# A change to a kernel

A Trainium2 kernel in raw Bass. Each change is traced through the code before it is run; then its result is given, and at the end why.

## The inputs

From the reference program:

~~~python
D_MODEL = 1024
BATCH = 1
SEQ = 128
DEPTH = 2
DEC_BATCH = 1
DEC_SEQ = 256
PAST_LEN = 128
GRID_W = 64
N_EVEN = (DEPTH + 1) // 2
N_ODD = DEPTH // 2
EPS = 1e-6
GN_EPS = 64e-5
ROPE_BASE = 10000.0
Q_BLOCK = 128
H_A = 4
DK_A = 64
DV_A = 128
ALPHA_RANK = 16
GATE_NORM = 16.0
CHUNK = 64
H_B = 8
N_B = 64
W_LORA = 64
A_LORA = 64
G_LORA = 128
H_C = 8
Q_RANK = 256
KV_RANK = 128
NOPE_C = 64
ROPE_C = 32
DV_C = 64
H_D = 4
DH_D = 64
DV_D = 128
N_EXPERTS = 16
N_GROUPS = 4
EXPERTS_PER_GROUP = N_EXPERTS // N_GROUPS
TOP_K = 2
D_FF_EXPERT = 512
MIX_WIDTH = H_A * DV_A + H_B * N_B
EVEN_SPLITS = (H_A * DK_A, H_A * DK_A, H_A * DV_A, H_A * DV_A, 2 * ALPHA_RANK,
               H_B * N_B, H_B * N_B, H_B * N_B, 2 * W_LORA, 2 * A_LORA, G_LORA)
ODD_SPLITS = (Q_RANK, KV_RANK, ROPE_C, H_D * 2 * DH_D, H_D * 2 * DH_D, H_D * DV_D)
EVEN_COLS = sum(EVEN_SPLITS)
ODD_COLS = sum(ODD_SPLITS)
kernel_name = 'hybrid_diffusion_prefix_trunk_step'
~~~

The reference program's inputs, by name, type and shape:

~~~text
x_prompt: float32 [1, 128, 1024]
x_sample: float32 [1, 256, 1024]
state_gla: float32 [1, 1, 2, 4, 64, 128]
state_rwkv: float32 [1, 1, 2, 8, 64, 64]
cache_mla_ckv: float32 [1, 1, 128, 128]
cache_mla_krope: float32 [1, 1, 128, 32]
cache_diff_k: float32 [1, 1, 4, 2, 128, 64]
cache_diff_v: float32 [1, 1, 4, 128, 128]
c: float32 [1, 1024]
c_ctx: float32 [1024]
norm_g: float32 [2, 2, 1024]
w_mod: float32 [2, 1024, 6144]
b_mod: float32 [2, 6144]
ev_w_in: float32 [1, 1024, 3488]
gla_a_up: float32 [1, 2, 16, 256]
gla_a_b: float32 [1, 2, 256]
gla_o_g: float32 [1, 128]
rw_w0: float32 [1, 2, 512]
rw_w2: float32 [1, 2, 64, 512]
rw_a0: float32 [1, 2, 512]
rw_a2: float32 [1, 2, 64, 512]
rw_g2: float32 [1, 128, 512]
rw_kk: float32 [1, 512]
rw_ka: float32 [1, 512]
rw_rk: float32 [1, 8, 64]
rw_gn_g: float32 [1, 512]
rw_gn_b: float32 [1, 512]
ev_w_out: float32 [1, 1024, 1024]
od_w_in: float32 [1, 1024, 1952]
mla_qa_g: float32 [1, 256]
mla_q_up: float32 [1, 256, 768]
mla_kva_g: float32 [1, 128]
mla_kv_up: float32 [1, 128, 1024]
mla_qn_g: float32 [1, 96]
mla_kn_g: float32 [1, 96]
diff_qn_g: float32 [1, 64]
diff_kn_g: float32 [1, 64]
diff_lam: float32 [1, 4, 64]
diff_subln_g: float32 [1, 128]
od_w_out: float32 [1, 1024, 1024]
moe_w_router: float32 [1024, 16]
moe_b_router: float32 [16]
moe_w_gate: float32 [2, 16, 1024, 512]
moe_w_up: float32 [2, 16, 1024, 512]
moe_w_down: float32 [2, 16, 512, 1024]
~~~

## The kernel

This version passes the check below. Parts that the changes do not touch are left out, as marked.

~~~python
import math
from contextlib import ExitStack
import concourse.bass as bass
from concourse import mybir
F32 = mybir.dt.float32
I32 = mybir.dt.int32
ALU = mybir.AluOpType
ACT = mybir.ActivationFunctionType
AX = mybir.AxisListType
P = 128
D = 1024
KD = D // P
TILES = 3
NTOK = TILES * P
CH = 64
EPS = 1e-6
GN_EPS = 64e-5
NE = 16
FF = 512
KF = FF // P
# ... lines 21 to 38 left out
GRP = 32
SETS = 3
CAP = SETS * GRP
# ... lines 42 to 46 left out
FS = 384
YS = 768
FULL = 6
SMALL = 2 * GRP
# ... lines 51 to 53 left out
NX = 9
ROWS = XROW + NX * CAP
# ... lines 56 to 78 left out
def build(nc, io, known):
    seen = {}
    count = {"pe": 0, "act": 0, "dve": 0, "pool": 0}
    with ExitStack() as ctx:
        def sb(name, cols, rows=P):
            return ctx.enter_context(nc.sbuf_tensor(name, [rows, cols], F32))
        sems = {}
        def sem(name):
            if name not in sems:
                sems[name] = ctx.enter_context(nc.semaphore(name))
            return sems[name]
# ... lines 90 to 96 left out
        def when(*name):
            engine, value = known.get(name, ("pe", 1)) if known is not None else ("pe", 1)
            if known and name not in known:
                raise KeyError(name)
            return sem(engine), value
# ... lines 102 to 109 left out
        PB = ctx.enter_context(nc.psum_tensor("PB", [P, 8, 512], F32))
# ... lines 111 to 127 left out
        Yd = nc.dram_tensor("expert_out", (ROWS, D), F32, kind="Internal").ap()
# ... lines 129 to 136 left out
        slot_dn = [ring[:, s * CHUNK:(s + 1) * CHUNK].rearrange("p (k n) -> p k n", k=KF) for s in range(SLOTS)]
        gatev = gate[:, :].rearrange("p (c s d) -> p c s d", c=2, s=2)
        mrow = gate[:, 0:D].rearrange("p (b n) -> p b n", b=2)
        scTv = scT[:, :].rearrange("p (k c) -> p k c", c=32)
        zeros = gate[:, D:2 * D]
# ... lines 142 to 144 left out
        def carve(at):
            pos = [at]
# ... lines 147 to 179 left out
        rw_gains = gate[:, 3 * D:4 * D]
        g2w = gate[:, 2 * D:2 * D + 512]
        sums = gate[:, 2 * D + 512:3 * D]
# ... lines 183 to 186 left out
        BIAS = [(33, 65), (64, 34)]
# ... lines 188 to 195 left out
        sqb = arena[:, 22352:22352 + D]
# ... lines 197 to 219 left out
        sq2 = take(2 * D).rearrange("p (b n) -> p b n", b=2)
# ... lines 221 to 229 left out
        PLACE_OF = {u: n % 2 for n, u in enumerate(TURNED)}
# ... lines 231 to 239 left out
        MOD_PAIRS = {p: mods_units[u] for p, u in zip((10, 12, 14, 16, 18), (17, 21, 25, 33, 37))}
        take = carve(0)
        slots_x = take(3 * CHUNK)
        xb = take(2 * D).rearrange("p (b d) -> p b d", b=2)
# ... lines 244 to 246 left out
        hid = take(2 * FS).rearrange("p (b n) -> p b n", b=2)
        hidT = take(2 * KF * CAP).rearrange("p (b n) -> p b n", b=2)
        yb = take(2 * YS).rearrange("p (b d) -> p b d", b=2)
# ... lines 250 to 252 left out
        yg = slots_x[:, 0:6 * D].rearrange("p (c d) -> p c d", c=6)
        htok = take(TILES * D).rearrange("p (t d) -> p t d", t=TILES)
        at_row = take(6 * CAP).rearrange("p (j n) -> p j n", j=6)
        at_block = take(6 * (NE + NX)).rearrange("p (j n) -> p j n", j=6)
        hot = take(2 * TILES * CAP).rearrange("p (e t n) -> p e t n", e=2, t=TILES)
        RING_OF = {4: 0, 5: 1, 2: 2}
        wplace = [ring[:, RING_OF[s] * CHUNK:(RING_OF[s] + 1) * CHUNK] if s in RING_OF else
# ... lines 260 to 267 stand in the diff
            return hT[:, FF * k:FF * k + FF] if k < 6 else gate[:, FF * (k - 6):FF * (k - 5)]
        def M(name):
            a, w = _M[name]
            return cmoe[:, a:a + w]
        def R(rows, name, lo=0, n=None):
            s, w = _R[name]
            return rows[:, s + lo:s + (w if n is None else lo + n)]
# ... lines 275 to 277 left out
        mods_chunk = {n: [ln] for n, ln in enumerate(mods_ein)}
        mods_gap = [(1, 1), (1, 2), (1, 3)]
        stream = [("mod", (0, n), ("modr", 0, n)) for n in range(EARLY_MODS)]
        for g in range(2):
            for n in range(7):
                stream += [("mix", MIX_EIN + n, ("ein", g, n))]
                if g:
                    stream += [("mod", ln, ("modr", *ln)) for ln in mods_chunk.get(n - 1, ())]
            stream += [("mod", ln, ("modr", *ln)) for at, ln in mods_unit.items() if at[0] == g]
        stream += [("mix", MIX_EOUT + n, ("outp", 0, n)) for n in range(2)]
        first, three = len(stream), EARLY_MODS + 7
        stream += [("mod", ln, ("modr", *ln)) for ln in mods_gap]
        stream += [("mix", MIX_OIN + n, ("oin", n)) for n in range(4)]
        stream += [("mod", ln, ("modr", *ln)) for ln in mods_units.values()]
# ... lines 292 to 295 left out
        lone = [i for i, (kind, ln, name) in enumerate(stream) if kind == "mod" and ln in mods_ein]
# ... lines 297 to 302 left out
        def steps(tag):
            return {n: sem(f"{tag}_{n}") for n in (
                "xT_p", "xT_a", "xT_v", "ga", "gu", "silu", "hid", "hT_p", "hT_v", "dn", "y_a", "y_v")}
        def loop(S, base, stride, land, land_base, rows, stores):
            return dict(S=S, base=base, k=stride, land=land, land_base=land_base, rows=rows, stores=stores)
        def steps_of(L, step, i, c):
            v = L["base"] + c + 1 + EARLY
            return L["S"][step], (v if i is None else i * L["k"] + v)
# ... lines 311 to 319 stand in the diff
            return CAP if c % 2 == 0 and LEAD <= c < LEAD + 2 * FULL else SMALL
        w_place = [sem(f"expert_w_landed{s}") for s in range(6)]
        blk = steps("blk")
        x_land = [sem(f"x_landed{b}") for b in range(2)]
        y_st = [sem(f"y_stored{b}") for b in range(2)]
        base_loop, extra_loop = [], []
        for l in range(2):
# ... lines 327 to 336 stand in the diff
        def _(sp):
            owner = [None] * SLOTS
            def load(kind, src, name):
                s = where[name]
                if owner[s] is not None:
# ... lines 342 to 347 left out
            def weights(l, m, e, place, landed):
                sp.dma_start(wplace[place], io["w_moe"][l][m][bass.ds(e, 1)].rearrange("e p n -> (e p) n")).then_inc(landed, 16)
            def early(l, m, e, place):
                weights(l, m, e, place, w_place[place])
            def gate_w(L, l, i, c, b, e):
                sp.wait_ge(*steps_of(L, "ga", i, c - 2))
                weights(l, 0, e, PLACE[b][0], w_place[PLACE[b][0]])
            def up_w(L, l, i, c, b, e):
                sp.wait_ge(*steps_of(L, "gu", i, c - 2))
                weights(l, 1, e, PLACE[b][1], w_place[PLACE[b][1]])
            def down_w(L, l, i, c, b, e):
                sp.wait_ge(*steps_of(L, "dn", i, c - 2))
                weights(l, 2, e, PLACE[b][2], w_place[PLACE[b][2]])
            def expert(at):
                return nc.sync.value_load(xtab[0:1, at], min_val=0, max_val=NE - 1)
            def experts(l):
                L = base_loop[l]
                def slots_free(*slots):
                    for m in slots:
                        if owner[m] is not None:
# ... lines 368 to 386 left out
                up = io["w_moe"][l][1][LEADERS[2]]
# ... lines 388 to 392 left out
                e3, e4 = expert(slice(3, 4)), expert(slice(4, 5))
# ... lines 394 to 399 left out
                sp.wait_ge(*steps_of(L, "dn", None, 0))
                early(l, 0, e4, 4)
                with sp.Fori(1, half - 2) as i:
                    es = [expert(bass.ds(i * 2 + n, 1)) for n in (1, 2, 3, 4)]
                    for n in range(2):
                        up_w(L, l, i, 2 + n, n, es[n + 1])
                        down_w(L, l, i, 1 + n, 1 - n, es[n])
                        gate_w(L, l, i, 3 + n, 1 - n, es[n + 2])
                e13, e14, e15 = [expert(slice(n, n + 1)) for n in range(NE - 3, NE)]
                up_w(L, l, None, NE - 2, 0, e14)
                down_w(L, l, None, NE - 3, 1, e13)
# ... lines 411 to 417 stand in the diff
                    sp.wait_ge(*steps_of(L, "gu", None, NE - 1))
                    sp.wait_ge(*steps_of(L, "dn", None, NE - 1))
                    with sp.Fori(0, NX) as i:
                        e = nc.sync.value_load(xtab[0:1, bass.ds(i + NE, 1)], min_val=0, max_val=NE - 1)
                        for m in range(3):
                            sp.wait_ge(*steps_of(X, ("ga", "gu", "dn")[m], i, -1))
                            weights(l, m, e, PLACE[0][m], X["land"][0][m])
                    sp.wait_ge(*steps_of(X, "gu", None, NX - 1))
                    sp.wait_ge(*steps_of(X, "dn", None, NX - 1))
                if l:
                    sp.wait_ge(*when("y_all", l))
                    return
                for n, item in enumerate(stream[first:first + len(mods_gap)]):
# ... lines 431 to 444 left out
            for item in stream[first + len(mods_gap):]:
# ... lines 446 to 452 left out
        def _(pool):
# ... lines 454 to 475 left out
            def level_blocks(g, n, q, v, lvl):
                w = (g, n, q)
                bab = G4[:, 2 * q:2 * q + 2, :].rearrange("p b (j n) -> p b j n", j=2)[:, :, :, 0:64]
                m4 = slice(4 * q, 4 * q + 4)
# ... lines 480 to 537 left out
            def experts(l):
# ... lines 539 to 541 left out
                L = base_loop[l]
                def gather(b, cap, col, landed):
                    pool.indirect_dma_start(xb[0:cap, b, :], None, Hd,
                                            bass.IndirectOffsetOnAxis(ap=tab[0:cap, col:col + 1], axis=0),
# ... lines 546 to 549 left out
                for c in range(2, NE):
                    if c >= 4:
                        pool.wait_ge(*steps_of(L, "xT_p", None, c - 2))
                    gather(c % 2, cap_of(c), RANK[c], x_land[c % 2])
                n_extra = nc.gpsimd.value_load(xtab[0:1, 31:32], min_val=0, max_val=NX)
                with pool.If(n_extra > 0):
                    X = extra_loop[l]
                    pool.wait_ge(*steps_of(L, "xT_p", None, NE - 2))
# ... lines 558 to 564 stand in the diff
                            yg[:, 3 * ch + t, :], None, Yd,
                            bass.IndirectOffsetOnAxis(ap=rows_i[:, 3 * ch + t:3 * ch + t + 1], axis=0))\
                            .then_inc(sem(f"combined{t}"), 16)
            experts(0)
            meet(pool, "pool", "moe0")
# ... lines 570 to 589 left out
        def _(pe):
            reader = [None] * 8
            def claim(b, *name):
                if reader[b] is not None:
# ... lines 594 to 602 left out
            def mod_rows(l, n, h, bank):
                w = slot[where[("modr", l, n)]]
                if h == 0:
                    chunk_landed("modr", l, n)
                    claim(bank, "mrow", l, n)
                for j in range(4):
                    ins = mm(PB[32 * j:32 * j + 32, bank, :], scTv[:, 4 * h + j, :], w[:, 4 * h + j, :], h == 0, h == 1)
                if h == 1:
                    ins.then_inc(*tick("pe", "modr", l, n))
            def mod_columns(l, n, bank, b):
                pe.wait_ge(*when("mrow", l, n))
                claim(bank, "modT", l, n)
                for j in range(4):
                    ins = tp(PB[:, bank, 128 * j:128 * j + 128], mrow[:, b, 128 * j:128 * j + 128])
                ins.then_inc(*tick("pe", "modp", l, n))
# ... lines 618 to 789 left out
            def prep(g, n, part, banks):
# ... lines 791 to 793 left out
                if part == 0:
# ... lines 795 to 798 left out
                    for m, bank in enumerate(banks):
                        row = BIAS[d][m]
# ... lines 801 to 852 left out
            def masked(h, a, ar):
                at = 256 * (h // 2 % 2) + 128 * a + 64 * ar
                return G4[:, 2 * (h // 4) + h % 2, at:at + 64]
            def levels(g, n, last):
# ... lines 857 to 881 left out
                for v in range(1, 6):
                    for q in range(2):
                        pe.wait_ge(*when("X", g, n, q, v - 1))
# ... lines 885 to 942 left out
            def chain(g, n, step):
# ... lines 944 to 950 left out
                else:
                    pe.wait_ge(*when("S", g, n, 0))
# ... lines 953 to 995 left out
            def table(l):
                pe.wait_ge(*when("blocks", l))
                claim(3, "table", l)
                for j in range(6):
                    ins = mm(PB[0:CAP, 3, 0:NE + NX], at_row[:, j, :], at_block[:, j, :], j == 0, j == 5)
                ins.then_inc(*tick("pe", "table_p", l))
            def rows_pick(L, l, c):
# ... lines 1003 to 1012 left out
                ins.then_inc(L["S"]["xT_p"], 1)
            def rows_T(L, i, c, b):
# ... lines 1015 to 1017 left out
                pe.wait_ge(*steps_of(L, "hT_v", i, c - L["k"]))
                for k in range(KD):
                    ins = tp(PB[:, k // 4, CAP * (k % 4):CAP * (k % 4) + CAP], xb[0:CAP, b, 128 * k:128 * k + 128], CAP)
                ins.then_inc(L["S"]["xT_p"], 1)
            def strips(bank, stat, cap, w, lo, hi, start, stop):
                rows = [stat[:, GRP * s:GRP * s + GRP] for s in range(cap // GRP)]
                n = lo.stop - lo.start
                for s, r in enumerate(rows):
                    mm(PB[GRP * s:GRP * s + GRP, bank, 0:n], r, w[:, lo], start, stop)
                for s, r in enumerate(rows):
                    if cap == CAP:
                        ins = mm(PB[CAP:P, bank, 128 * s:128 * s + 128], r, w[:, hi], start and s == 0, stop, skip_group_check=True)
                    else:
                        ins = mm(PB[cap + GRP * s:cap + GRP * s + GRP, bank, 0:n], r, w[:, hi], start, stop)
                return ins
            def gate_up(L, i, c, b, cap, places=None):
                pe.wait_ge(*steps_of(L, "xT_a", i, c))
                pe.wait_ge(*steps_of(L, "xT_v", i, c))
                pe.wait_ge(*steps_of(L, "silu", i, c - L["k"]))
                first = FS if cap == CAP else FF // 2
                for m in range(2):
                    if m:
                        pe.wait_ge(*steps_of(L, "hid", i, c - L["k"]))
                    place = (places or PLACE[b])[m]
                    if place == 6:
                        pe.wait_ge(sem("seventh_landed"), 32 * (L["base"] // NE) + 32)
                    elif places:
                        pe.wait_ge(w_place[place], 16 * LOADS[place] * (L["base"] // NE) + 16)
                    else:
                        pe.wait_ge(*loads_of(L, L["land"][b][m], L["land_base"][b][m], i, c))
                    for k in range(KD):
                        ins = strips(2 + 2 * m + b, xT[:, b, CAP * k:CAP * k + cap], cap, weight_rows(place, k, FF),
                                     slice(0, first), slice(first, FF), k == 0, k == KD - 1)
                    ins.then_inc(L["S"][("ga", "gu")[m]], 1)
            def hidden_T(L, i, c, b, cap, ahead):
                pe.wait_ge(*steps_of(L, "hid", i, c))
                pe.wait_ge(*steps_of(L, "xT_a", i, c + ahead))
                if cap == CAP:
                    for k in range(SETS):
                        tp(PB[:, 0, CAP * k:CAP * k + CAP], hid[0:CAP, b, 128 * k:128 * k + 128], CAP)
                    for s in range(SETS):
                        ins = nc.tensor.transpose(PB[:, 0, FS - CAP + GRP * s:FS - CAP + GRP * s + GRP],
                                                  hid[CAP:P, b, 128 * s:128 * s + 128], ident[CAP:P, CAP:P])
                else:
                    for k in range(2):
                        ins = tp(PB[:, 0, 128 * k:128 * k + 128], hid[:, b, 128 * k:128 * k + 128])
                ins.then_inc(L["S"]["hT_p"], 1)
            def down(L, i, c, b, cap, place=None):
                pe.wait_ge(*steps_of(L, "hT_v", i, c))
                pe.wait_ge(*steps_of(L, "y_a", i, c - 1))
                pe.wait_ge(*steps_of(L, "y_v", i, c - 1))
                if place is None:
                    place = PLACE[b][2]
                    pe.wait_ge(*loads_of(L, L["land"][b][2], L["land_base"][b][2], i, c))
                else:
                    pe.wait_ge(w_place[place], 16 * LOADS[place] * (L["base"] // NE) + 16)
                for h in range(2):
                    lo, hi = (slice(FS * h, FS * h + FS), slice(YS + 128 * h, YS + 128 * h + 128)) if cap == CAP else \
                        (slice(256 * h, 256 * h + 256), slice(512 + 256 * h, 768 + 256 * h))
                    for k in range(KF):
# ... lines 1078 to 1083 stand in the diff
                    for b in banks:
                        if reader[b] is not None:
                            pe.wait_ge(*when(*reader[b]))
                        reader[b] = None
                def pair(i, caps, at=0):
                    for n in (1, 2):
                        c = at + n
                        lead = i is None and at == 0 and n == 1
                        rows_T(L, i, c + 1, (n + 1) % 2)
                        down(L, i, c - 1, (n - 1) % 2, caps[n - 1], FIRST[0][2] if lead else None)
                        hidden_T(L, i, c, n % 2, caps[n], 1)
# ... lines 1095 to 1098 left out
                gate_up(L, None, 0, 0, SMALL, FIRST[0])
                rows_pick(L, l, 1)
                banks_free(3, 5, 6, 7)
                hidden_T(L, None, 0, 0, SMALL, 1)
                gate_up(L, None, 1, 1, SMALL, FIRST[1])
                pair(None, [cap_of(n) for n in range(4)])
# ... lines 1105 to 1113 stand in the diff
                    for step in ("hT_v", "y_a", "y_v"):
                        pe.wait_ge(*steps_of(L, step, None, NE - 1))
                    with pe.Fori(0, NX) as i:
                        rows_T(X, i, 0, 0)
                        gate_up(X, i, 0, 0, CAP)
                        hidden_T(X, i, 0, 0, CAP, 0)
                        down(X, i, 0, 0, CAP)
                if l == 0:
# ... lines 1122 to 1130 stand in the diff
                    pe.wait_ge(*when("ocn", t))
                    claim(4 + t % 2, "cqT", t)
                    for k in range(2):
                        tp(PB[:, 4 + t % 2, 128 * k:128 * k + 128], O[:, t, OCQ + 128 * k:OCQ + 128 * k + 128])
                    ins = tp(PB[:, 4 + t % 2, 256:384], O[:, t, OCKV:OCKV + 128])
# ... lines 1136 to 1166 left out
            def attend():
# ... lines 1168 to 1223 left out
                def mod4(b):
                    for h in range(2):
                        mod_rows(*mods_units[4 * b + 1], h, 5)
# ... lines 1227 to 1229 left out
                for b in range(4):
# ... lines 1231 to 1236 left out
                    if b < 3:
                        mod_columns(*mods_units[4 * b + 1], 4, 0)
                    if b < 2:
                        mod4(b + 1)
                for p in PAIRS_AT:
# ... lines 1242 to 1250 left out
                    if p in MOD_PAIRS:
                        for h in range(2):
                            mod_rows(*MOD_PAIRS[p], h, 5)
# ... lines 1254 to 1268 left out
            for g, tiles in enumerate(((0,), (1, 2))):
# ... lines 1270 to 1272 left out
                def ahead(n):
# ... lines 1274 to 1312 left out
                for n in range(len(units[g])):
                    last = n + 1 == len(units[g])
# ... lines 1315 to 1323 left out
                if g == 0:
                    even_gate(0, 0, 7, "omix", 0, 0)
                    pe.wait_ge(*when("S", g, n, 1))
# ... lines 1327 to 1344 left out
        def _(act):
# ... lines 1346 to 1469 left out
            def mod_row(l, n, bank, b):
                act.wait_ge(*when("modr", l, n))
                fn(mrow[:, b, :], PB[:, bank, :], ACT.Copy, "mrow", l, n)
            def gla_rates(g, i):
# ... lines 1474 to 1478 left out
                fn(zab[:, i, :], zab[:, i, :], ACT.Ln, "ln", g, i, bias=1.0)
# ... lines 1480 to 1486 left out
            def totals(g, n):
# ... lines 1488 to 1491 left out
                if n:
                    act.wait_ge(*when("S", g, n - 1, 1))
                fn(small[:, 32:40], PB[:, 1, 16:24], ACT.Exp, "e_wc", g, n, scale=-RW / 2, bias=C("bias", 6, 1))
            def gla_turn(g, n):
# ... lines 1496 to 1498 left out
                for c in range(2):
                    for e in range(2):
                        fn(GT[64 * c:64 * c + 64, :, e:4:2, :],
                           PB[64 * e:64 * e + 64, 7, :].rearrange("p (a j c n) -> p c a j n", a=2, j=2, c=2)[:, c, :, :, :],
                           ACT.Copy, *(("GT", g, n) if c and e else ()))
# ... lines 1504 to 1523 left out
            def turns(g, n):
                for j in (0, 2):
                    act.wait_ge(*when("tT", g, n, j))
                    fn(TT[:, j, :, :].rearrange("p a n -> p (a n)"), PB[:, TURN[j], :], ACT.Copy, "TT", g, n, j)
            def set_of(ap, q):
                return ap[:, 4 * q:4 * q + 4, :].rearrange("p h n -> p (h n)")
            def levels(g, n, last):
                totals(g, n)
                for v in range(1, 6):
                    for q in range(2):
                        act.wait_ge(*when("t1", g, n, q, v))
                        fn(set_of(T18, q), PB[:, q, 0:256], ACT.Copy, "T1", g, n, q, v)
                    if v == 1:
                        act.wait_ge(*when("rh", g, n))
                        fn(RH.rearrange("p h n -> p (h n)"), PB[:, 2, :], ACT.Copy, "RH", g, n, scale=-1.0)
                        mod_row(*mods_unit[g, n], 6, 0)
                        gla_sums(g, n)
                    if v == 2 and not last:
                        prep(g, n + 1, 0, (2, 3))
                    if v == 3:
                        gla_turn(g, n)
                        if g and last:
# ... lines 1546 to 1549 left out
                    if v == 4 and not last:
                        prep(g, n + 1, 1, (2, 3))
                    if v == 5 and not last:
                        prep(g, n + 1, 2, (2, 3))
            def chain_out(g, n):
                act.wait_ge(*when("yy", g, n, 1))
                fn(yR[:, units[g][n][0], :], PB[:, 3, :], ACT.Copy, "Y", g, n)
            def solve(g, n, first):
                for q in range(2):
                    act.wait_ge(*when("ww", g, n, q))
                    fn(set_of(WW, q), PB[:, q, 0:256], ACT.Copy, "W", g, n, q, scale=-1.0)
                if first[n]:
                    act.wait_ge(*when("gr", g, n, 1))
                    fn(oG[:, units[g][n][0], :], PB[:, 6, :], ACT.Copy, "gout", g, n)
                act.wait_ge(*when("maps", g, n))
                fn(QT.rearrange("p h n -> p (h n)"), PB[:, 0, :], ACT.Copy, "QT", g, n)
# ... lines 1566 to 1571 left out
            def rows_copy(L, i, c, b):
                act.wait_ge(*steps_of(L, "xT_p", i, c))
                act.wait_ge(*steps_of(L, "gu", i, c - L["k"]))
                nc.scalar.activation(xT[:, b, 0:4 * CAP], PB[:, 0, 0:4 * CAP], ACT.Copy).then_inc(L["S"]["xT_a"], 1)
            def silu(L, i, c, b, cap):
                act.wait_ge(*steps_of(L, "ga", i, c))
# ... lines 1578 to 1591 stand in the diff
                            .then_inc(L["stores"][0][b], 16)
                        continue
                    act.dma_start(Yd[row, YS + 128 * h:YS + 128 * h + 128].rearrange("(s p) n -> p s n", s=SETS),
                                  yb[CAP:P, b, FS * h:FS * h + FS].rearrange("p (s n) -> p s n", s=SETS))\
                        .then_inc(L["stores"][0][b], 16)
            def experts(l):
                L = base_loop[l]
                rows_copy(L, None, 0, 0)
                nc.scalar.activation(xT[:, 0, 4 * CAP:8 * CAP], PB[:, 1, 0:4 * CAP], ACT.Copy).then_inc(L["S"]["xT_v"], 1)
                silu(L, None, 0, 0, SMALL)
                rows_copy(L, None, 1, 1)
                silu(L, None, 1, 1, SMALL)
                def rows_of(c):
                    return slice(CAP * RANK[c], CAP * RANK[c] + cap_of(c))
                for c in range(LEAD):
                    rows_copy(L, None, c + 2, c)
                    store(L, None, c, c, rows_of(c), SMALL)
                    silu(L, None, c + 2, c, cap_of(c + 2))
                with act.Fori(1, half - 2) as i:
                    rows_copy(L, i, 2, 0)
                    store(L, i, 0, 0, bass.ds(i * CAP + CAP, CAP), CAP)
                    silu(L, i, 2, 0, CAP)
                    rows_copy(L, i, 3, 1)
                    store(L, i, 1, 1, bass.ds(i * CAP + 7 * CAP, SMALL), SMALL)
                    silu(L, i, 3, 1, SMALL)
                for c in (NE - 2, NE - 1):
                    rows_copy(L, None, c, c % 2)
# ... lines 1619 to 1641 stand in the diff
            act.wait_ge(sem("ld_cols"), 16)
            act.wait_ge(*when("scT0"))
            fn(scTv[:, :, 0:2], cols[:, COL_C:COL_C + 16].rearrange("p (k c) -> p k c", c=2), ACT.Silu, "scT")
            act.wait_ge(sem("ld_x"), 16)
            square(0, 0, 0)
            for n in range(EARLY_MODS):
                mod_row(0, n, n % 2, n % 2)
# ... lines 1649 to 1653 left out
            for g, tiles in enumerate(((0,), (1, 2))):
# ... lines 1655 to 1659 left out
                def ahead(n):
# ... lines 1661 to 1664 left out
                    if g and n == 2:
                        act.wait_ge(*when("omix", 0, 0))
                        act.wait_ge(*when("zeros"))
                        act.dma_start(Yd[0:XROW, :].rearrange("(b p) d -> p b d", p=CAP)[SMALL:CAP, :, :], bc(zeros[SMALL:CAP, :], 1, NE))\
                            .then_inc(sem("y_zero"), 16)
                    if g and n == 5:
                        act.dma_start(Yd[XROW:ROWS, :].rearrange("(b p) d -> p b d", p=CAP), bc(zeros[0:CAP, :], 1, NX))\
# ... lines 1672 to 1686 left out
                def mods_beside(n):
                    for ln in mods_chunk.get(n, ()):
                        mod_row(*ln, 5, mods_ein.index(ln) % 2)
                copies(("ein", g), tiles, 7, EVEN, E, ahead)
# ... lines 1691 to 1703 left out
            fn(tmpE[1], PB[:, 4, :], ACT.Copy, "gmc", 1, 0)
# ... lines 1705 to 1707 left out
            for l in range(2):
                if l == 1:
# ... lines 1710 to 1713 left out
                    for b in range(4):
                        if b < 3:
                            mod_row(*mods_units[4 * b + 1], 5, 0)
# ... lines 1717 to 1734 left out
                    for p in PAIRS_AT:
                        if p - 1 in MOD_PAIRS:
                            mod_row(*MOD_PAIRS[p - 1], 5, 0)
# ... lines 1738 to 1756 left out
                for t in range(TILES):
                    for b in range(2):
                        act.wait_ge(*when("htok_p", l, t, b))
                        fn(htok[:, t, 512 * b:512 * b + 512], PB[:, 2 * t + b, :], ACT.Copy, "htok_c", l, t, b)
# ... lines 1761 to 1777 left out
        def _(dve):
            V = nc.vector
# ... lines 1780 to 1798 left out
            def mod_chunk(l, n, bank):
                col = modTv[:, l, 4 * n:4 * n + 4, :]
                dve.wait_ge(*when("modp", l, n))
                red(col, PB[:, bank, :].rearrange("p (j s c) -> p j c s", j=4, s=4)[:, :, 0:2, :])
                tt(col, col, bc(cols[:, COL_BM + 48 * l + 4 * n:COL_BM + 48 * l + 4 * n + 4], 2, 2), ALU.add, "modT", l, n)
                for s in range(2):
                    if n == 6 * s + 3:
                        ng = bc(cols[:, COL_NG + 8 * (2 * l + s):COL_NG + 8 * (2 * l + s) + 8], 2, 2)
                        stt(mulAv[:, l, s, :, :], modTv[:, l, 24 * s + 8:24 * s + 16, :], 1.0, ng, ALU.add, ALU.mult,
                            "mulA", l, s)
# ... lines 1809 to 1862 left out
            def gla_rates(g, i):
                dve.wait_ge(*when("ln", g, i))
# ... lines 1865 to 1906 left out
            def gram(g, n):
                d = units[g][n][1]
                tri, lvl_t = (C("tri0"), C("lvl1")) if d == 0 else (C("tri1"), C("lvl0"))
                for q in range(2):
# ... lines 1911 to 1917 left out
                    X = X8[:, 4 * q:4 * q + 4, :]
# ... lines 1919 to 2044 left out
            def route(l):
                at = [0]
                def w(n):
                    at[0] += n
                    return route_w[:, at[0] - n:at[0]]
                sel, c2, gsc, grank, big, picked = w(48), w(192), w(12), w(48), w(768), w(6)
                rank, f0, f1, gw, row, ge = w(48), w(48), w(48), w(48), w(48), w(48)
                cum, xbk, off, ov, rec = w(16), w(16), w(16), w(16), w(4)
                block, place_in = w(6), w(6)
                key, rk, base, cap = w(16), w(16), w(16), w(16)
# ... lines 2055 to 2080 left out
                step(V.reciprocal(rec[:, 0:TILES], rec[:, 0:TILES]))
# ... lines 2082 to 2101 left out
                ts(base, rk, float(CAP), None, ALU.mult, None)
                ts(cap, rk, LEAD + FULL - 0.5, float(CAP - SMALL), ALU.is_lt, ALU.mult)
                stt(cap, rk, LEAD - 0.5, cap, ALU.is_ge, ALU.mult)
                ts(cap, cap, float(SMALL), None, ALU.add, None)
                tt(ov, cum, cap, ALU.subtract)
# ... lines 2107 to 2113 left out
                tt(ov, ov, base, ALU.subtract)
                tt(ov, ov, cap, ALU.subtract)
                tt(v16(ge), place, bc(cap, 1, TILES), ALU.is_ge)
                tt(v16(row), place, bc(base, 1, TILES), ALU.add, "place", l)
                tt(v16(ge), v16(ge), bc(ov, 1, TILES), ALU.mult)
                tt(row, row, ge, ALU.add)
                for ch, f in enumerate((f0, f1)):
                    tt(c2[:, 0:48], f, gw, ALU.mult)
                    red(gatek[:, 3 * ch:3 * ch + 3], v16(c2[:, 0:48]))
                    tt(f, f, row, ALU.mult)
                    red(picked[:, 3 * ch:3 * ch + 3], v16(f))
                nb = NE + NX
# ... lines 2126 to 2133 left out
                tt(big[:, 0:16 * NX].rearrange("p (b e) -> p b e", e=16), bc(cum, 1, NX),
                   M("extra").rearrange("p (b e) -> p b e", e=16), ALU.is_le)
                red(off[:, 0:NX], big[:, 0:16 * NX].rearrange("p (b e) -> p b e", e=16))
                ts(off[:, 0:NX], off[:, 0:NX], float(NE - 1), None, ALU.min, None)
                cp(xtab[:, NE:NE + NX], off[:, 0:NX])
# ... lines 2139 to 2145 left out
            def rows_copy(L, i, c, b):
                dve.wait_ge(*steps_of(L, "xT_p", i, c))
                dve.wait_ge(*steps_of(L, "gu", i, c - L["k"]))
                V.tensor_copy(xT[:, b, 4 * CAP:8 * CAP], PB[:, 1, 0:4 * CAP]).then_inc(L["S"]["xT_v"], 1)
            def hidden(L, i, c, b, cap):
                dve.wait_ge(*steps_of(L, "silu", i, c))
                dve.wait_ge(*steps_of(L, "gu", i, c))
                dve.wait_ge(*steps_of(L, "hT_p", i, c - L["k"]))
                n = FS if cap == CAP else FF // 2
                V.tensor_tensor(hid[:, b, 0:n], sil[:, b, 0:n], PB[:, 4 + b, 0:n], ALU.mult).then_inc(L["S"]["hid"], 1)
            def hidden_copy(L, i, c, b, cap):
# ... lines 2157 to 2167 stand in the diff
                    for n in (1, 2):
                        c = at + n
                        rows_copy(L, i, c + 1, (n + 1) % 2)
                        out_copy(L, i, c - 1, (n - 1) % 2, caps[n - 1])
                        hidden_copy(L, i, c, n % 2, caps[n])
                        hidden(L, i, c + 1, (n + 1) % 2, caps[n + 1])
                hidden(L, None, 0, 0, SMALL)
                rows_copy(L, None, 1, 1)
                hidden_copy(L, None, 0, 0, SMALL)
                hidden(L, None, 1, 1, SMALL)
                pair(None, [cap_of(n) for n in range(4)])
# ... lines 2179 to 2192 stand in the diff
                        hidden_copy(X, i, 0, 0, CAP)
# ... lines 2194 to 2200 stand in the diff
                dve.wait_ge(*when("gate", l, 1, 3))
                y0, y1 = yg[:, t, :], yg[:, 3 + t, :]
                stt(y0, y1, gatek[:, 3 + t:4 + t], y0, ALU.mult, ALU.add)
                tt(y0, y0, gatev[:, 0 if t == 0 else 1, 1, :], ALU.mult)
                tt(xv[:, t, :], xv[:, t, :], y0, ALU.add, "x_moe", l, t)
# ... lines 2206 to 2226 left out
            def heads_norm(n):
# ... lines 2228 to 2231 left out
                step(V.reciprocal(r, r))
# ... lines 2233 to 2262 left out
            def odd_prepare():
# ... lines 2264 to 2270 left out
                step(V.reciprocal(small[:, 0:6], small[:, 0:6]))
# ... lines 2272 to 2286 left out
                for n in range(len(head_items)):
# ... lines 2288 to 2297 left out
                    if n == 5:
                        dve.wait_ge(*when("root", "d"))
                        step(V.reciprocal(small[:, 80:128], small[:, 80:128]))
# ... lines 2301 to 2306 left out
            def attend():
# ... lines 2308 to 2315 left out
                def out(u):
# ... lines 2317 to 2319 left out
                    if m < 8:
                        rec = small[:, 240 + u % 8:241 + u % 8]
                        if u % 2 == 0:
                            pair = small[:, 240 + u % 8:242 + u % 8]
                            step(V.reciprocal(pair, pair))
# ... lines 2325 to 2328 left out
                def combined(u):
                    at, b = 240 + (u - 1) % 8, PLACE_OF[u]
                    part, rec = small[:, 68:69], small[:, 248 + 2 * b:250 + 2 * b]
                    dve.wait_ge(*when("prob", u))
                    step(V.reciprocal(rec, small[:, at:at + 2]))
                    stt(part, rec[:, 1:2], small[:, at:at + 1], small[:, 62:63], ALU.mult, ALU.mult)
# ... lines 2335 to 2340 left out
                def subnorm(t):
                    od, r = h8(mix[t % 2][:, 512:1024], 4), small[:, 0:4]
                    dve.wait_ge(*when("root", "dd", t))
                    step(V.reciprocal(r, r))
# ... lines 2345 to 2354 left out
                def sums4(b):
                    dve.wait_ge(*when("prob4", b))
                    red(small[:, 248:252], prob4[b % 2], "sum4", b)
                    step(V.reciprocal(small[:, 248:252], small[:, 248:252]))
# ... lines 2359 to 2373 left out
                for b in range(4):
# ... lines 2375 to 2380 left out
                    if b < 3:
                        mod_chunk(*mods_units[4 * b + 1], 4)
# ... lines 2383 to 2385 left out
                for p in PAIRS_AT:
                    if p - 2 in MOD_PAIRS:
                        mod_chunk(*MOD_PAIRS[p - 2], 5)
# ... lines 2389 to 2407 left out
            step(V.memset(scT[:, :], 0.0), "scT0")
            step(V.memset(zeros, 0.0), "zeros")
            step(V.memset(small[:, 70:80], 0.0))
            norm_rows(0, 0, 0, 0)
            dve.wait_ge(sem("ld_cols"), 16)
            dve.wait_ge(sem("ld_const"), 16)
            for n in range(EARLY_MODS):
# ... lines 2415 to 2421 stand in the diff
            norm_rows(0, 0, 2, 2)
            for g, tiles in enumerate(((0,), (1, 2))):
                if g == 0:
                    step(V.memset(loT[32:64, :, 3, :], 1.0))
                def ahead(n):
# ... lines 2427 to 2430 left out
                    if g and n in (1, 2, 3):
                        for ln in mods_chunk[n - 1]:
                            mod_chunk(*ln, {1: 4, 2: 4, 3: 7}[n])
# ... lines 2434 to 2453 left out
                copies(("ein", g), tiles, 7, EVEN, E, ahead)
# ... lines 2455 to 2510 left out
def constants():
# ... lines 2512 to 2523 left out
    put("half", np.arange(P)[:, None] // CH == np.arange(2)[None, :])
    row, col = np.arange(P)[:, None] % CH, np.arange(CH)[None, :]
    pair = [(row >> (v + 1) == col >> (v + 1), (row >> v) % 2, (col >> v) % 2) for v in range(6)]
    put("lvl0", np.concatenate([near & (r == 0) & (k == 1) for near, r, k in pair], 1))
    put("lvl1", np.concatenate([near & (r == 1) & (k == 0) for near, r, k in pair], 1))
    put("tri0", np.concatenate([row < col, row <= col], 1))
    put("tri1", np.concatenate([row > col, row >= col], 1))
    put("eye", row == col)
# ... lines 2532 to 2539 left out
    for name, v in (("earlier", a < b), ("ones", 1.0), ("pos", np.arange(NE)), ("extra", np.arange(16 * NX) // 16),
                    ("rank", RANK), ("edge", CAP * np.arange(NE + NX + 1)), ("low", np.arange(CAP)),
# ... lines 2542 to 2547 left out
    for kind, dim in (("c", 32), ("d", 64)):
        half = dim // 2
# ... lines 2550 to 2605 left out
    io = {n: nc.dram_tensor(f"in_{n}", s, F32, kind="ExternalInput").ap() for n, s in shapes.items()}
    for n, s in _OUTS.items():
        io[n] = nc.dram_tensor(f"out_{n}", s, F32, kind="ExternalOutput").ap()
# ... lines 2609 to 2624 left out
~~~

## The check

Each version is built for the chip and then run in the instruction-level simulator with its race detector on. The run must end, and the outputs must be finite and agree with the reference within bounds. A version can fail by a data race, a semaphore race, a deadlock, NaN or inf, wrong values, a read of memory that it has not written, or a refusal by the build. The simulator fills memory that was never written with NaN and refuses most reads of bytes that still belong to an earlier tile.

## Change 1, to the kernel above

~~~diff
--- before.py
+++ after.py
@@ -260,8 +260,9 @@
                   slots_x[:, (0, 1, 3).index(s) * CHUNK:((0, 1, 3).index(s) + 1) * CHUNK] for s in range(6)]
         PLACE = [(4, 5, 3), (1, 2, 0)]
         FIRST = [(0, 1, 4), (2, 3), (5, 6)]
-        LOADS = (9, 8, 8, 8, 7, 7)
+        LOADS = (8, 8, 8, 8, 7, 7)
         SPLIT = 6 * FF
+        LAST_BANKS = (3, 5)
         def weight_rows(place, k, n):
             if place < 6:
                 return wplace[place][:, n * k:n * k + n]
@@ -311,9 +312,10 @@
         def loads_of(L, sems, base, i, c):
             v = base + 16 * (c // L["k"] + 1)
             return sems, (v if i is None else i * 16 + v)
-        def stores_of(L, sems, base, i, c):
-            v = base + 48 * (c // L["k"] + 1)
-            return sems, (v if i is None else i * 48 + v)
+        def stores_of(L, b, i, c):
+            sems, before, each = L["stores"][0][b], L["stores"][1], L["stores"][2][b]
+            v = each * (before + c // L["k"] + 1)
+            return sems, (v if i is None else i * each + v)
         half = NE // 2
         LEADERS = (0, 2, 1)
         def cap_of(c):
@@ -327,10 +329,10 @@
             lead = {(0, 0): -16, (0, 1): -16, (1, 2): 16}
             bases = [[16 * LOADS[PLACE[b][m]] * l + lead.get((b, m), 0) for m in range(3)] for b in range(2)]
             base_loop.append(loop(blk, l * NE, 2, [[w_place[s] for s in PLACE[b]] for b in range(2)], bases,
-                                  (x_land, 16 * ((half - 1) * l - 1)), (y_st, 48 * half * l + 48)))
+                                  (x_land, 16 * ((half - 1) * l - 1)), (y_st, half * l + 1, (48, 32))))
             ext = [sem(f"ext{l}_w_landed{m}") for m in range(3)]
             extra_loop.append(loop(steps(f"ext{l}"), 0, 1, [ext], [[0] * 3],
-                                   ([sem(f"ext{l}_x_landed")], 0), ([sem(f"ext{l}_y_stored")], 48)))
+                                   ([sem(f"ext{l}_x_landed")], 0), ([sem(f"ext{l}_y_stored")], 1, (48,))))
         units = [[(0, 0), (0, 1)], [(0, 0), (1, 1), (1, 0), (0, 1)]]
         block = ctx.enter_context(nc.Block())
         @block.sync
@@ -411,7 +413,11 @@
                 gate_w(L, l, None, NE - 1, 1, e15)
                 up_w(L, l, None, NE - 1, 1, e15)
                 down_w(L, l, None, NE - 2, 0, e14)
-                down_w(L, l, None, NE - 1, 1, e15)
+                sp.wait_ge(*steps_of(L, "dn", None, NE - 3))
+                last = io["w_moe"][l][2][bass.ds(e15, 1)].rearrange("e p n -> (e p) n")
+                for k in range(KF):
+                    sp.dma_start(weight_rows(PLACE[1][2], k, D), last[:, D * k:D * k + D])\
+                        .then_inc(sem(f"last_landed{k}"), 16)
                 n_extra = nc.sync.value_load(xtab[0:1, 31:32], min_val=0, max_val=NX)
                 with sp.If(n_extra > 0):
                     X = extra_loop[l]
@@ -558,7 +564,9 @@
                     for i in range(NX):
                         pool.wait_ge(*steps_of(X, "xT_p", None, i - 1))
                         gather(0, CAP, NE + i, X["rows"][0][0])
-                pool.wait_ge(*when("y_all", l))
+                    pool.wait_ge(*stores_of(X, 0, None, NX - 1))
+                for b in range(2):
+                    pool.wait_ge(*stores_of(L, b, None, NE - 2 + b))
                 for t in range(TILES):
                     for ch in range(2):
                         pool.indirect_dma_start(
@@ -1078,6 +1086,16 @@
                         at = cap * k if cap == CAP else 128 * (k % 2) + 64 * (k // 2)
                         ins = strips(6 + h, hidT[:, b, at:at + cap], cap, weight_rows(place, k, D), lo, hi, k == 0, k == KF - 1)
                 ins.then_inc(L["S"]["dn"], 1)
+            def down_last(L, l):
+                c, b = NE - 1, 1
+                pe.wait_ge(*steps_of(L, "hT_v", None, c))
+                for k in range(KF):
+                    pe.wait_ge(sem(f"last_landed{k}"), 16 * (l + 1))
+                    at = 128 * (k % 2) + 64 * (k // 2)
+                    for h in range(2):
+                        ins = strips(LAST_BANKS[h], hidT[:, b, at:at + SMALL], SMALL, weight_rows(PLACE[b][2], k, D),
+                                     slice(256 * h, 256 * h + 256), slice(512 + 256 * h, 768 + 256 * h), k == 0, k == KF - 1)
+                ins.then_inc(L["S"]["dn"], 1)
             def experts(l):
                 L = base_loop[l]
                 def banks_free(*banks):
@@ -1105,9 +1123,9 @@
                 with pe.Fori(1, half - 2) as i:
                     pair(i, (CAP, SMALL, CAP, SMALL))
                 pair(None, [cap_of(NE - 4 + n) for n in range(4)], NE - 4)
+                hidden_T(L, None, NE - 1, 1, SMALL, 0)
                 down(L, None, NE - 2, 0, SMALL)
-                hidden_T(L, None, NE - 1, 1, SMALL, 0)
-                down(L, None, NE - 1, 1, SMALL)
+                down_last(L, l)
                 n_extra = nc.tensor.value_load(xtab[0:1, 31:32], min_val=0, max_val=NX)
                 with pe.If(n_extra > 0):
                     X = extra_loop[l]
@@ -1122,9 +1140,9 @@
                     for m, ln in enumerate(mods_gap + [None]):
                         if ln:
                             for h in range(2):
-                                mod_rows(*ln, h, 2 + m % 2)
+                                mod_rows(*ln, h, m % 2)
                         if m:
-                            mod_columns(*mods_gap[m - 1], 4 + (m - 1) % 2, (m - 1) % 2)
+                            mod_columns(*mods_gap[m - 1], 2 + 2 * ((m - 1) % 2), (m - 1) % 2)
                 pe.wait_ge(*when("y_all", l))
             def latents_T():
                 for t in range(TILES):
@@ -1578,14 +1596,17 @@
                 act.wait_ge(*steps_of(L, "hid", i, c - L["k"]))
                 n = FS if cap == CAP else FF // 2
                 nc.scalar.activation(sil[:, b, 0:n], PB[:, 2 + b, 0:n], ACT.Silu).then_inc(L["S"]["silu"], 1)
-            def store(L, i, c, b, row, cap):
+            def store(L, i, c, b, row, cap, bank=6):
                 act.wait_ge(*steps_of(L, "dn", i, c))
-                act.wait_ge(*stores_of(L, L["stores"][0][b], L["stores"][1], i, c - L["k"]))
+                act.wait_ge(*stores_of(L, b, i, c - L["k"]))
                 n = FS if cap == CAP else 256
-                nc.scalar.activation(yb[:, b, 0:n], PB[:, 6, 0:n], ACT.Copy).then_inc(L["S"]["y_a"], 1)
+                nc.scalar.activation(yb[:, b, 0:n], PB[:, bank, 0:n], ACT.Copy).then_inc(L["S"]["y_a"], 1)
                 act.wait_ge(*steps_of(L, "y_a", i, c))
                 act.wait_ge(*steps_of(L, "y_v", i, c))
                 act.dma_start(Yd[row, 0:2 * n], yb[0:cap, b, 0:2 * n]).then_inc(L["stores"][0][b], 16)
+                if b:
+                    act.dma_start(Yd[row, 512:D], yb[SMALL:P, b, 0:512]).then_inc(L["stores"][0][b], 16)
+                    return
                 for h in range(2):
                     if cap == SMALL:
                         act.dma_start(Yd[row, 512 + 256 * h:768 + 256 * h], yb[SMALL:P, b, 256 * h:256 * h + 256])\
@@ -1619,23 +1640,23 @@
                     store(L, None, c - 2, c % 2, rows_of(c - 2), cap_of(c - 2))
                     silu(L, None, c, c % 2, SMALL)
                 for c in (NE - 2, NE - 1):
-                    store(L, None, c, c % 2, rows_of(c), SMALL)
+                    store(L, None, c, c % 2, rows_of(c), SMALL, LAST_BANKS[0] if c == NE - 1 else 6)
                 n_extra = nc.scalar.value_load(xtab[0:1, 31:32], min_val=0, max_val=NX)
                 with act.If(n_extra > 0):
                     X = extra_loop[l]
                     for b in range(2):
-                        act.wait_ge(*stores_of(L, y_st[b], L["stores"][1], None, NE - 2 + b))
+                        act.wait_ge(*stores_of(L, b, None, NE - 2 + b))
                     with act.Fori(0, NX) as i:
                         rows_copy(X, i, 0, 0)
                         silu(X, i, 0, 0, CAP)
                         store(X, i, 0, 0, bass.ds(i * CAP + XROW, CAP), CAP)
-                    act.wait_ge(*stores_of(X, X["stores"][0][0], X["stores"][1], None, NX - 1))
+                    act.wait_ge(*stores_of(X, 0, None, NX - 1))
                 for b in range(2):
-                    act.wait_ge(*stores_of(L, y_st[b], L["stores"][1], None, NE - 2 + b))
+                    act.wait_ge(*stores_of(L, b, None, NE - 2 + b))
                 fn(small[:, 254:255], small[:, 75:76], ACT.Copy, "y_all", l)
                 if l == 0:
                     for m, ln in enumerate(mods_gap):
-                        mod_row(*ln, 2 + m % 2, m % 2)
+                        mod_row(*ln, m % 2, m % 2)
             def chosen(l, t):
                 act.wait_ge(sem(f"combined{t}"), 32 * (l + 1))
                 fn(yg[:, t, :], yg[:, t, :], ACT.Copy, "chosen0", l, t, scale=gatek[:, t:t + 1])
@@ -2157,11 +2178,11 @@
                 dve.wait_ge(*steps_of(L, "hT_p", i, c))
                 dve.wait_ge(*steps_of(L, "dn", i, c - L["k"]))
                 V.tensor_copy(hidT[:, b, 0:KF * cap], PB[:, 0, 0:KF * cap]).then_inc(L["S"]["hT_v"], 1)
-            def out_copy(L, i, c, b, cap):
+            def out_copy(L, i, c, b, cap, bank=7):
                 dve.wait_ge(*steps_of(L, "dn", i, c))
-                dve.wait_ge(*stores_of(L, L["stores"][0][b], L["stores"][1], i, c - L["k"]))
+                dve.wait_ge(*stores_of(L, b, i, c - L["k"]))
                 n = FS if cap == CAP else 256
-                V.tensor_copy(yb[:, b, n:2 * n], PB[:, 7, 0:n]).then_inc(L["S"]["y_v"], 1)
+                V.tensor_copy(yb[:, b, n:2 * n], PB[:, bank, 0:n]).then_inc(L["S"]["y_v"], 1)
             def experts(l):
                 L = base_loop[l]
                 def pair(i, caps, at=0):
@@ -2179,14 +2200,14 @@
                 with dve.Fori(1, half - 2) as i:
                     pair(i, (CAP, SMALL, CAP, SMALL))
                 pair(None, [cap_of(NE - 4 + n) for n in range(4)], NE - 4)
+                hidden_copy(L, None, NE - 1, 1, SMALL)
                 out_copy(L, None, NE - 2, 0, SMALL)
-                hidden_copy(L, None, NE - 1, 1, SMALL)
-                out_copy(L, None, NE - 1, 1, SMALL)
+                out_copy(L, None, NE - 1, 1, SMALL, LAST_BANKS[1])
                 n_extra = nc.vector.value_load(xtab[0:1, 31:32], min_val=0, max_val=NX)
                 with dve.If(n_extra > 0):
                     X = extra_loop[l]
                     for b in range(2):
-                        dve.wait_ge(*stores_of(L, y_st[b], L["stores"][1], None, NE - 2 + b))
+                        dve.wait_ge(*stores_of(L, b, None, NE - 2 + b))
                     with dve.Fori(0, NX) as i:
                         rows_copy(X, i, 0, 0)
                         hidden(X, i, 0, 0, CAP)
@@ -2194,7 +2215,7 @@
                         out_copy(X, i, 0, 0, CAP)
                 if l == 0:
                     for m, ln in enumerate(mods_gap):
-                        mod_chunk(*ln, 4 + m % 2)
+                        mod_chunk(*ln, 2 + 2 * (m % 2))
             def combine(l, t):
                 dve.wait_ge(*when("chosen0", l, t))
                 dve.wait_ge(sem(f"combined{t}"), 32 * (l + 1))
@@ -2415,7 +2436,7 @@
                 mod_chunk(0, n, 2 + n % 2)
             modulated(0, 0, (0,))
             ahead = [(S[name], EARLY) for S in [blk] + [X["S"] for X in extra_loop] for name in S]
-            ahead += [(n, 48) for n in y_st + [X["stores"][0][0] for X in extra_loop]]
+            ahead += [(n, each) for L in [base_loop[0]] + extra_loop for n, each in zip(L["stores"][0], L["stores"][2])]
             for n, (which, value) in enumerate(ahead):
                 V.memset(small[:, 80 + n:81 + n], 0.0).then_inc(which, value)
             norm_rows(0, 0, 1, 1)
~~~

### Trace

1. Hunks in order.
 - `LOADS` place 0 goes 9→8, and `LAST_BANKS = (3, 5)` is new.
 - `stores_of` takes `b` and uses a per-buffer increment.
 - `y_st` becomes `(half*l+1, (48, 32))`; the extras become `1, (48,)`.
 - sp: expert 15's down weights arrive as four DMAs on `last_landed{k}`.
 - pool: the `y_all` wait is replaced by store waits.
 - pe: `down_last` writes banks 3 and 5; `hidden_T(15)` moves ahead of `down(14)`; the gap modulations move to banks 0/1 and 2/4.
 - act: `store` takes `bank`, and b=1 issues two DMAs; `mod_row` uses banks 0/1.
 - dve: `out_copy` takes `bank`; the tail is reordered; `mod_chunk` uses banks 2/4.
 - Seeds: `each` replaces 48.

2. Load counts on place 0. It receives expert 0's gate (`FIRST[0][0]` = 0) and the down weights of odd experts through `PLACE[1][2]` = 0. Experts 1,3,…,13 give 7 and the gate 1, so 8 per layer on `w_place[0]`; the eighth odd load is now on `last_landed`. The wait for expert 13 in layer 0 is base 16 plus 16·(6+1) = 128 = 8·16. Layer 1's first gate waits 16·8+16 = 144, the ninth load. The constant agrees.

3. Store counts. Seeds are 48 and 32. In layer 0, c=0 waits on c−2: each·(1−1+1) = each, the seed. In the loop at i=1, c=0, the value is each·1 + each = 2·each, meaning the seed plus store 0; correct, since this store is expert 2. At c=14 the end value is 48·9 = 432 = 48+8·48; for c=15 it is 32·9 = 288 = 32+8·32. Layer 1 starts from each·(9−1+1) = each·9, the same totals. Extras end at 48·(1+8+1) = 480 = 48+9·48. Each buffer's store waits for that buffer's previous one before refilling `yb`, so no two stores share the semaphore in flight.

4. Do the b=1 increments always sum to 32? `cap_of` gives CAP only for even c, and the loop passes `SMALL` for b=1. Hence n=256: the first DMA moves `yb[0:64, 1, 0:512]`, the second `yb[SMALL:P, b, 0:512]` into columns 512:1024. The old pair of halves moved the same bytes. The `return` skips the old `h` loop; b=0 still issues 16+32. Extras use b=0 only.

5. The sp tail. The removed `down_w` waited on `dn` of NE-3; the new `steps_of(L, "dn", None, NE - 3)` is that wait. The pieces `wplace[0][:, D*k:D*k+D]`, k=0..3, fill 4096 columns, exactly what `strips` reads through `weight_rows(PLACE[b][2], k, D)`. Each `last_landed{k}` gains 16 per layer and is waited at 16·(l+1), so a partial landing cannot satisfy it. The old `w_place[0]` value is demanded by nobody for expert 15.

6. Does `down_last` overwrite banks 3 and 5 while they are read? Expert 15's gate lies in bank 2+1=3, read by `silu`; its up product is in bank 4+1=5, read by `hidden`. `hidden` waits `silu`, `hidden_T` waits `hid`, `hidden_copy` waits `hT_p`, and `down_last` waits `hT_v` of 15. That chain covers both readers. The dropped `y_a`/`y_v` waits protected banks 6 and 7, which it does not write. Each bank gets its own start at k==0, with four strips in separate quadrants, so interleaving h inside k keeps each accumulation intact.

7. `hidden_T(15)` now precedes `down(14)`, whose `hT_v(14)` wait used to stand before any rewrite of bank 0. Can the transposes overwrite bank 0 under `hidden_copy(14)`? `hidden_T(15)` waits `hid` of 15. In the DVE's `pair` at 12, n=2 runs `hidden_copy(L, i, c, ...)` for 14 and then `hidden(..., c + 1, ...)` for 15. The Trainium skill's PSUM page gives VectorE a strict FIFO queue, and engine-attached increments fire on completion, so `hid(15)` follows the end of the bank-0 read. The VectorE page's warning on same-engine read-after-write concerns a later op reading too early; here the second op's completion is what PE waits for. `xT_a(15)` covers ACT's read of that bank. This is the thinnest order in the change, but it holds.

8. Deadlock in the new tail order? PE runs hidden_T(15), down(14), down_last; DVE runs hidden_copy(15), out_copy(14), out_copy(15). hidden_copy(15) needs `hT_p(15)` and `dn(13)`, both earlier on PE. down(14) needs `y_a(13)` and `y_v(13)`: ACT's loop at c=15 does store 13, and DVE's pair does `out_copy(13)`. down_last needs hidden_copy(15), ahead of the out copies. store(15) needs `dn(15)` and `y_v(15)`. No cycle appears.

9. Expert 15's outputs. ACT reads bank 3 by `LAST_BANKS[0]`, DVE bank 5 by `LAST_BANKS[1]`, both after `dn(15)`. In the extra branch PE first waits `hT_v`, `y_a`, `y_v` of NE-1. Otherwise layer 0 goes to the gap modulations.

10. Gap banks. Rows m=0,1,2 use banks 0,1,0; columns use 2+2·((m−1)%2) = 2,4,2; ACT reads `m % 2` and DVE `2 + 2 * (m % 2)` = 2,4,2. All agree. Bank 0's last expert reader is `hidden_copy(15)`, waited by `down_last`; bank 1's is `xT_v(15)`, waited by `gate_up(15)`; banks 2 and 4 were read before `hid(14)`, waited by `hidden_T(14)`. After extras, `hidden_T` and `down` of X give the same cover. Reuse of bank 0 at m=2 passes through `claim`. Banks 3, 5, 6 and 7 are not touched until `pe.wait_ge(*when("y_all", l))`.

11. Pool without `y_all`. It gathers from `Yd` into `yg`, `slots_x` columns 0:6144, which are place 0 and half of place 1. Its waits are 432 and 288 (layer 0), plus 480 inside the If when extras run. Store 15 was issued after `dn(15)`, so every PE read of those places is finished, and PE had waited for all four `last_landed` pieces. Extras' down weights are in place 3, columns 8192 on, outside `yg`. The wait for `y_zero` is left out; any wait ACT made before its stores carries over through them.

12. Seeds. `base_loop[0]` gives two entries and each extra one; 36 step semaphores plus 4 make 40 columns, `small[:, 80:120]`, unchanged. Four new semaphores join a total that cannot be formed from the printed lines.

13. Weighing: every count closes and every moved read has a wait. The riskiest access is `hidden_T(15)` writing bank 0, closed by `pe.wait_ge(*steps_of(L, "hid", i, c))` with the DVE order hidden_copy(14), hidden(15). Should that fail, a data race would come first. The forecast is a pass.

Verdict before the run: it passes the check (chance of passing: 84 in 100).

### Result

The version passed the check. It also gave the right result on a Trainium2 chip.

## Why change 1 passed

A near version failed with a data race:

~~~text
PsumBankConflict: PSUM bank conflict (core 0): PE WRITE(PB) and the earlier Activation READ(PB) both use PSUM bank 2, partitions 0-31, and nothing orders them: the earlier instruction is Activation instruction #376 and engine PE is only synchronized with Activation instructions through #371.
Prior Instruction I-10974 : ACT Activation wait:S[y_stored1]>=256 out=[dt.float32@arena_set+18944:[[27240, 128], [1, 256]]] in=[dt.float32@PB_set+1024:[[4096, 128], [1, 256]], 0, 1, 0] func=ActivationFunctionType.Copy  update:S[blk_y_a]++1
[cut]
~~~

From that version to this one:

~~~diff
--- before.py
+++ after.py
@@ -263,5 +263,5 @@
         LOADS = (8, 8, 8, 8, 7, 7)
         SPLIT = 6 * FF
-        LAST_BANKS = (2, 4)
+        LAST_BANKS = (3, 5)
         def weight_rows(place, k, n):
             if place < 6:
@@ -1090,6 +1090,4 @@
                 c, b = NE - 1, 1
                 pe.wait_ge(*steps_of(L, "hT_v", None, c))
-                pe.wait_ge(*steps_of(L, "silu", None, c - 1))
-                pe.wait_ge(*steps_of(L, "hid", None, c - 1))
                 for k in range(KF):
                     pe.wait_ge(sem(f"last_landed{k}"), 16 * (l + 1))
@@ -1143,7 +1141,7 @@
                         if ln:
                             for h in range(2):
-                                mod_rows(*ln, h, 2 + m % 2)
+                                mod_rows(*ln, h, m % 2)
                         if m:
-                            mod_columns(*mods_gap[m - 1], 4 + (m - 1) % 2, (m - 1) % 2)
+                            mod_columns(*mods_gap[m - 1], 2 + 2 * ((m - 1) % 2), (m - 1) % 2)
                 pe.wait_ge(*when("y_all", l))
             def latents_T():
@@ -1659,5 +1657,5 @@
                 if l == 0:
                     for m, ln in enumerate(mods_gap):
-                        mod_row(*ln, 2 + m % 2, m % 2)
+                        mod_row(*ln, m % 2, m % 2)
             def chosen(l, t):
                 act.wait_ge(sem(f"combined{t}"), 32 * (l + 1))
@@ -2218,5 +2216,5 @@
                 if l == 0:
                     for m, ln in enumerate(mods_gap):
-                        mod_chunk(*ln, 4 + m % 2)
+                        mod_chunk(*ln, 2 + 2 * (m % 2))
             def combine(l, t):
                 dve.wait_ge(*when("chosen0", l, t))
~~~

The easiest place to break is right after `down_last`. In layer 0, PE goes on to the gap modulations while ACT and DVE are still copying expert 15's result, and PE waits for `y_a` and `y_v` of expert 15 only inside the extra branch. Safety therefore rests on bank choice: `LAST_BANKS = (3, 5)` against `mod_rows(*ln, h, m % 2)` (banks 0 and 1).

The near version had `LAST_BANKS = (2, 4)` and wrote modulation rows in `2 + m % 2`. Its message names the ACT read: input offset 1024 = 2·512 is bank 2, 256 wide, and `y_stored1>=256` is 32·(1+6+1), the wait of store 15 in layer 0. The PE write is likely the first `mod_rows` strip (j = 0, partitions 0-31, m = 0), since the message does not print that instruction.

The present banks are free in time. Bank 0 is covered by `hT_v` of 15 in `down_last`, bank 1 by `xT_v` of 15 in `gate_up`, and banks 2 and 4 by `hid` of 14 in `hidden_T`.

The rule comes from the message (one bank, unordered engines). The Trainium skill's PSUM page agrees that a TensorE write against a ScalarE read in one bank and quadrant raises `PSUM_COLLISION`. The near version on a chip: not run.

The trace in hindsight. The forecast was right. Step 10 decided it: rows in 0,1,0 and columns in 2,4,2 stay off banks 3 and 5, and it names the earlier readers' waits; step 9 places expert 15's reads in those banks. Step 13 ranked bank 0 under `hidden_T(15)` as riskiest, while the near run broke at the banks of the last output, which step 10 had closed. Recounts hold: 128 and 144 for place 0, 432, 288 and 480 for the stores, 40 seed columns. Step 11 rested on a left-out line for `y_zero`, step 10 partly on the body of `claim`, and step 12 could not form the semaphore total. The pass settles those for this build and the inputs run.

To carry over. When a change moves an accumulator to other PSUM banks, list every later PE write before the next full wait and check that each avoids those banks or waits for their last ACT and DVE readers.
